# A change to a kernel

A Trainium2 kernel in raw Bass. Each change is traced through the code before it is run; then its result is given, and at the end why.

## The inputs

From the reference program:

~~~python
D_MODEL = 1024
BATCH = 1
SEQ = 256
DEPTH = 2
CHUNK = 64
N_A_LAYERS = max(1, DEPTH // 2)
N_B_LAYERS = DEPTH - N_A_LAYERS
N_HEADS = 16
HEAD_DIM = D_MODEL // N_HEADS
Q_BLOCK = 128
CONV_K = 31
N_EXPERTS = 16
N_GROUPS = 4
EXPERTS_PER_GROUP = N_EXPERTS // N_GROUPS
TOP_K = 2
D_EXPERT = D_MODEL
MOE_BLOCK = 256
ALPHA = (2.0 * DEPTH) ** 0.25
BETA = (8.0 * DEPTH) ** -0.25
LN_EPS = 1e-5
kernel_name = "yoco_conformer_fox_grouped_moe_deepnorm"
_drawn_inputs = setup_inputs
def setup_inputs(seed: int = 0) -> dict:
    key = jax.random.key(seed)
    ks = jax.random.split(key, 32)
    D, H, F, E = D_MODEL, N_HEADS, D_EXPERT, N_EXPERTS
    f32 = jnp.float32
    def nrm(i, shape, scale):
        return jax.random.normal(ks[i], shape, f32) * scale
    w_kvf = jnp.concatenate([
        nrm(20, (D, D), D ** -0.5),
        nrm(21, (D, D), BETA * D ** -0.5),
        nrm(22, (D, H), 0.1 * D ** -0.5)], axis=1)
    return {
        "x": nrm(0, (BATCH, SEQ, D), 1.0),
        "c": nrm(1, (BATCH, D), 1.0),
        "w_ada": nrm(2, (DEPTH, D, 6 * D), 0.1 * D ** -0.5),
        "b_ada": nrm(3, (DEPTH, 6 * D), 0.01),
        "ln_mix_g": 1.0 + nrm(4, (DEPTH, D), 0.02),
        "ln_mix_b": nrm(5, (DEPTH, D), 0.02),
        "ln_ffn_g": 1.0 + nrm(6, (DEPTH, D), 0.02),
        "ln_ffn_b": nrm(7, (DEPTH, D), 0.02),
        "w_pw1": nrm(8, (N_A_LAYERS, D, 2 * D), D ** -0.5),
        "b_pw1": nrm(9, (N_A_LAYERS, 2 * D), 0.01),
        "w_dw": nrm(10, (N_A_LAYERS, CONV_K, 1, D), CONV_K ** -0.5),
        "b_dw": nrm(11, (N_A_LAYERS, D), 0.01),
        "conv_ln_g": 1.0 + nrm(12, (N_A_LAYERS, D), 0.02),
        "conv_ln_b": nrm(13, (N_A_LAYERS, D), 0.02),
        "w_pw2": nrm(14, (N_A_LAYERS, D, D), BETA * D ** -0.5),
        "b_pw2": nrm(15, (N_A_LAYERS, D), 0.01),
        "w_ada_kv": nrm(16, (D, 2 * D), 0.1 * D ** -0.5),
        "b_ada_kv": nrm(17, (2 * D,), 0.01),
        "w_kvf": w_kvf,
        "b_f": 1.0 + 4.0 * jax.random.uniform(ks[23], (H,), f32),
        "w_q": nrm(24, (N_B_LAYERS, D, D), D ** -0.5),
        "w_o": nrm(25, (N_B_LAYERS, D, D), BETA * D ** -0.5),
        "router_w": nrm(26, (D, E), D ** -0.5),
        "router_b": nrm(27, (E,), 0.01),
        "w_gate": nrm(28, (DEPTH, E, D, F), D ** -0.5),
        "w_up": nrm(29, (DEPTH, E, D, F), D ** -0.5),
        "w_down": nrm(30, (DEPTH, E, F, D), BETA * F ** -0.5),
    }
def setup_inputs(seed=0):
    import zlib
    import numpy as np
    out = dict(_drawn_inputs(seed))
    spreads = {}
    factors = {'b_pw1': 3.617, 'conv_ln_g': 3.615, 'b_ada_kv': 4.046}
    for name, (base, spread) in spreads.items():
        noise = np.random.default_rng([zlib.crc32(name.encode()), seed]).standard_normal(out[name].shape)
        drawn = base * np.exp(spread * noise) if base else spread * noise
        out[name] = __import__('jax').numpy.asarray(drawn.astype(out[name].dtype))
    for name, factor in factors.items():
        out[name] = (out[name] * factor).astype(out[name].dtype)
    return out
~~~

## The kernel

This version passes the check below. Parts that the changes do not touch are left out, as marked.

~~~python
import collections
import math
from contextlib import ExitStack
import concourse.bass as bass
from concourse import mybir
F32 = mybir.dt.float32
I32 = mybir.dt.int32
ALU = mybir.AluOpType
ACT = mybir.ActivationFunctionType
AX = mybir.AxisListType
P = 128
BANK = 512
SLOTS = 32
STRIPS = 4
# ... lines 15 to 18 left out
def trunk_kernel(nc, x, c, w_ada, b_ada, ln_mix_g, ln_mix_b, ln_ffn_g, ln_ffn_b,
# ... lines 20 to 22 left out
    DEPTH, E, D, F = w_gate.shape
    SEQ = x.shape[1]
    TAPS = w_dw.shape[1]
    HEADS = b_f.shape[0]
    HD = D // HEADS
    GROUPS, PER = 4, 4
    TT = SEQ // P
    KD = D // P
    KH = KD // 2
    HALF = D // 2
    PAD = TAPS - 1
    ALPHA = (2.0 * DEPTH) ** 0.25
    assert (D, F, TT, HD, E, DEPTH) == (1024, 1024, 2, 64, GROUPS * PER, 2)
    QUART = D // STRIPS
    NC = QUART // P
    assert HALF == BANK and SLOTS * STRIPS == P
    ROW_KV, MOD_ROWS = 7, 8
    BIAS_ROW, BIAS_KV, NORM_ROW, ONE_ROW = 8, 40, 72, 96
    NORM_ROWS = (NORM_ROW, NORM_ROW + 32)
    ROW_BA, ROW_BB, ROW_BDW, ROW_LNG, ROW_LNB = range(TAPS, TAPS + 5)
# ... lines 43 to 45 left out
    ADA_G = 4
# ... lines 47 to 49 left out
    L_ADA0_G2 = L_ADA0_G1 + ADA_G
    L_PW2 = L_ADA0_G2 + ADA_G
    L_ADAKV = L_PW2 + 2
    L_MOE0 = L_ADAKV + ADA_G
    L_ADA1_G1 = L_MOE0 + 6 * E
    L_WK = L_ADA1_G1 + ADA_G
# ... lines 56 to 67 stand in the diff
        l = next((l for l, first in enumerate((L_MOE0, L_MOE1)) if first <= i < first + 6 * E), None)
        if l is not None and i == (L_MOE0, L_MOE1)[l] + RING:
# ... lines 70 to 77 left out
        earlier.append(None if i in opens else last_in.get(s))
# ... lines 79 to 82 left out
        if index in BY_VECTOR:
# ... lines 84 to 91 left out
    wide_ada = [[w_ada[l, :, g * 2048:(g + 1) * 2048].rearrange("(p j k) f -> j p k f", j=ADA_G, k=2)
                 for g in range(3)] for l in range(DEPTH)]
# ... lines 94 to 105 left out
    with ctx:
        def sb(name, shape, dt=F32):
            return ctx.enter_context(nc.sbuf_tensor(name, shape, dt))
        def sem(name):
            return ctx.enter_context(nc.semaphore(name))
# ... lines 111 to 113 left out
        xs = sb("xs", [P, TT, D])
        hs = sb("hs", [P, TT, D])
        work = sb("work", [P, 7168 + KD * SEQ])
        hT = work[:, 7168:7168 + KD * SEQ].rearrange("p (k t) -> p k t", k=KD)
        rows = sb("rows", [P, BANK])
# ... lines 119 to 124 left out
        ident = sb("ident", [P, P])
        before = sb("before", [P, P])
        upto = sb("upto", [P, P])
        ones = sb("ones", [P, P])
# ... lines 129 to 133 left out
        acol = sb("acol", [P, 4, 2, KD])
# ... lines 135 to 140 left out
        eps = sb("eps", [P, 1])
        negm = sb("negm", [P, TT])
        stats = sb("stats", [P, TT, STRIPS, 6])
        mv = sb("mv", [P, TT, 2])
        rstd = sb("rstd", [P, TT])
# ... lines 146 to 190 left out
        colrows = part(D)
        brow = part(D)
# ... lines 193 to 197 left out
        QT = part(KD * SEQ, to="p (k t) -> p k t", k=KD)
# ... lines 199 to 206 left out
        XT_all = xs[:, :, :].rearrange("p t d -> p (t d)")
        PAIRS = HEADS // 2
# ... lines 209 to 214 stand in the diff
        rmax, nmax, rsum, rinv = (part(2 * HEADS, to="p (i s) -> p i s", i=PAIRS) for _ in range(4))
        PRT = [hflat[:, 4 * 3 * P:5 * 3 * P], part(3 * P)]
        assert at[0] <= 7168 - SEQ
        PS = ctx.enter_context(nc.psum_tensor("PS", [P, 8, BANK], F32))
        B_GATE, B_UP, B_Y, B_M = 4, 5, 6, 7
        gate_ps, up_ps, X_ps, XT_ps = (PS[:, b, 0:QUART] for b in (4, 5, 6, 7))
        hhT_ps, y_ps, GWT_ps = (PS[:, b, QUART:2 * QUART] for b in (4, 7, 6))
        def sums(t, s):
            at = QUART * (STRIPS * t + s) if STRIPS == 2 else BANK * s + QUART * t
            return PS[:, at // BANK, at % BANK:at % BANK + QUART]
        landed = [[sem(f"landed{i}_{part}") for part in range(2)] for i in range(RING + EXTRA)]
        half_free = sem("half_free")
# ... lines 227 to 235 left out
        acc_g2_ready = sem("acc_g2_ready")
# ... lines 237 to 241 left out
        x_done = sem("x_done")
# ... lines 243 to 255 left out
        col_copied = sem("col_copied")
        acol_part = sem("acol_part")
        acol_ready = sem("acol_ready")
        shift_ready = sem("shift_ready")
        n_half = sem("n_half")
        XT_begun = sem("XT_begun")
        x_kept = sem("x_kept")
        ada_done = sem("ada_done")
        ada_added = sem("ada_added")
        spread = sem("spread")
        spread_used = sem("spread_used")
        h_ready = sem("h_ready")
        h_turned = sem("h_turned")
        gain_kept = sem("gain_kept")
        hT_by_act = sem("hT_by_act")
        hT_by_dve = sem("hT_by_dve")
# ... lines 272 to 280 left out
        csd_ready = sem("csd_ready")
# ... lines 282 to 288 stand in the diff
        parts_copied = sem("parts_copied")
# ... lines 290 to 326 left out
        sums_done = sem("sums_done")
        yb_copied = sem("yb_copied")
        g2_spread = sem("g2_spread")
        g2_kept = sem("g2_kept")
# ... lines 331 to 365 left out
        def by_chunk(a):
            return a.rearrange("s (h p k) -> s h k p", h=2, k=KH)
        def sums_chunks(t, h):
            tile = PS[:, 2 * h:2 * h + 2, QUART * t:QUART * (t + 1)]
            return tile.rearrange("s b (p k) -> s b p k", k=KH)
        def hs_chunks(t, h):
            tile = hs[:, t, h * HALF:(h + 1) * HALF]
            return tile.rearrange("s (k b p) -> s b p k", b=2, k=KH)
        def chunks(tile, t):
            return tile[:, t, :].rearrange("s (h k p) -> s h k p", h=2, k=KH)
# ... lines 376 to 383 left out
        OF_FFN0, OF_KV, OF_Q, OF_FFN1 = range(4)
# ... lines 385 to 388 left out
        def _(sp):
# ... lines 390 to 405 left out
            def load_wide(index, w):
                for j in range(ADA_G):
                    load(index + j, w[j])
# ... lines 409 to 424 left out
            load_wide(L_ADA1_G1, wide_ada[1][1])
            load_pair(L_WK, wk_h)
# ... lines 427 to 434 stand in the diff
            pool.memset(rows[:, :], 0.0).then_inc(rows_zeroed, 1)
            pool.wait_ge(rows_zeroed, 1)
            pool.memset(rows[ONE_ROW:ONE_ROW + 1, :], 1.0).then_inc(rows_zeroed, 1)
            pool.wait_ge(rows_zeroed, 2)
            pool.memset(ident[:, :], 0.0).then_inc(consts, 1)
# ... lines 440 to 442 left out
            pool.memset(ones[:, :], 1.0).then_inc(consts, 1)
# ... lines 444 to 522 left out
        def _(act):
# ... lines 524 to 536 left out
            for r, w in ((0, w_dw[0, 0:16, 0, :]), (16, w_dw[0, 16:TAPS, 0, :]), (ROW_BA, b_pw1.rearrange("o (r d) -> (o r) d", r=2)), (ROW_BDW, b_dw),
                         (ROW_LNG, conv_ln_g), (ROW_LNB, conv_ln_b)):
                act.dma_start(colrows[r:r + w.shape[0], :], w).then_inc(colrows_in, 16)
            for r in range(4):
                act.dma_start(brow[32 * r:32 * r + 1, :], b_pw2).then_inc(brow_in, 16)
# ... lines 542 to 547 stand in the diff
                for b in (0, 2):
                    act.wait_ge(h_turned, 4 * turned[0] + b + 1)
                    for k in (2 * b, 2 * b + 1):
                        last = act.activation(hT[:, k, :], PS[:, b, (k % 2) * SEQ:(k % 2 + 1) * SEQ], ACT.Identity,
                                              bias=shift[:, k:k + 1], scale=scale[:, k:k + 1])
                    last.then_inc(hT_by_act, 1)
                turned[0] += 1
            cols = [0]
# ... lines 556 to 596 stand in the diff
                act.wait_ge(logits_parted, 2 * l + 1)
                act.activation(parts[:, 0, :], PS[:, B_GATE, 0:SEQ], ACT.Copy).then_inc(parts_kept, 1)
# ... lines 599 to 602 left out
                def take_x(n):
                    act.wait_ge(X_summed, n + l)
                    act.activation(Xg, X_ps, ACT.Copy).then_inc(X_copied, 1)
# ... lines 606 to 698 left out
            act.activation(crstd, PS[:, 6, 0:SEQ], ACT.Sqrt, scale=1.0 / D, bias=eps[:, 0:1]).then_inc(csd_ready, 1)
            for k in range(KD):
# ... lines 701 to 710 stand in the diff
                act.activation(KT[:, 2 * b:2 * b + 2, :], PS[:, b, :].rearrange("p (k t) -> p k t", k=2),
                               ACT.Copy).then_inc(k_copied, 1)
            copy_cols(1, 4, 5)
            for kk in range(2):
                act.wait_ge(f_parted, kk + 1)
                act.activation(fparts[:, kk, :], PS[:, 2 + kk, 0:SEQ], ACT.Copy).then_inc(f_kept, 1)
# ... lines 717 to 746 left out
            for i in range(PAIRS + 2):
# ... lines 748 to 751 left out
                if i >= 2:
# ... lines 753 to 765 stand in the diff
            act.wait_ge(out_done, 16 * TT)
        @block.tensor
        def _(pe):
            def quarter(index, k, n):
                return slot(index).rearrange("p (k f) -> p k f", k=n)[:, k, :]
            def arrived(index, part):
                pe.wait_ge(landed[home[index]][part], due[index])
            owed = [0]
            def behind(ins):
                if owed[0]:
                    ins.then_inc(half_free, owed[0])
                    owed[0] = 0
            adas = [0]
            def bias_rows(index, bank):
                pe.wait_ge(rows_in, ROWS)
                pe.wait_ge(ada_added, adas[0])
                adas[0] += 1
                l, g = {L_ADA0_G0: (0, 0), L_ADA0_G1: (0, 1), L_ADA0_G2: (0, 2), L_ADA1_G0: (1, 0), L_ADA1_G1: (1, 1),
                        L_ADA1_G2: (1, 2), L_ADAKV: (None, None)}[index]
                for q in range(4):
                    row = BIAS_KV + q if l is None else BIAS_ROW + 12 * l + 4 * g + q
                    of_one = q >= 2 if l is None else 2 * g + q // 2 in (1, 2, 4, 5)
                    from_row = (row_or_one if of_one else ident)[:, row:row + 1].to_broadcast([P, 32])
                    last = pe.matmul(PS[32 * q:32 * q + 32, bank, :], from_row, rows[:, :], start=(index in BY_VECTOR),
                                     stop=False, tile_position=(0, 32 * q), skip_group_check=True)
            def ada_load(index, j, bank):
                if j == (ADA_G - 1 if index == L_ADAKV else 2):
                    bias_rows(index, bank)
                for kk in range(2):
                    k = 2 * j + kk
                    arrived(index + j, kk)
                    for q in range(4):
                        last = pe.matmul(PS[32 * q:32 * q + 32, bank, :], cact[:, k:k + 1].to_broadcast([P, 32]),
                                         quarter(index + j, kk, 2)[:, q * BANK:(q + 1) * BANK],
                                         start=(k == 0), stop=(k == KD - 1), tile_position=(0, 32 * q),
                                         skip_group_check=True)
                        if kk == q == 0:
                            behind(last)
                if j < ADA_G - 1:
                    last.then_inc(half_free, 1)
                else:
                    last.then_inc(ada_done, 1)
                    owed[0] = 1
            def ada(index, bank):
                for j in range(ADA_G):
                    ada_load(index, j, bank)
            spreads = [0]
            def spread_row(row, bank):
# ... lines 814 to 822 left out
                last.then_inc(spread, 1)
                spreads[0] += 1
            def spread_g2(l):
                for q in range(STRIPS):
                    s, first, row = 2 + q // 2, QUART * (q % 2), 32 * (2 + q // 2) + 3 * l + 3
                    last = pe.matmul(PS[32 * q:32 * q + 32, (7, 6)[l], BANK - QUART:BANK],
                                     ident[32 * s:32 * s + 32, row:row + 1].to_broadcast([32, 32]),
# ... lines 830 to 841 stand in the diff
            def spread_mod(l, v, bank):
                spread_row(lambda i: 32 * (2 * (v % 2) + i) + 1 + 3 * l + v // 2, bank)
            def spread_ln(n, l, bank):
                spread_row(lambda i: NORM_ROWS[i] + 2 * n + l, bank)
            hs_turned = [0]
            def turn_h(chunk, norms=None):
                for t in range(TT):
                    if norms is not None:
                        of_sums = norms % 2 == 0
                        pe.wait_ge(h_ready, TT * (norms - 1) + (TT if of_sums else t + 1))
                        pe.wait_ge(n_half, TT * (norms - 1) + (TT if of_sums else t + 1))
                    for k in range(KD):
                        last = pe.transpose(PS[:, k // 2, (k % 2) * SEQ + t * P:(k % 2) * SEQ + (t + 1) * P],
                                            chunk(t, k), ident[:, :])
# ... lines 856 to 861 stand in the diff
                by = (hT_by_act, hT_by_dve)[k // 2 % 2]
                pe.wait_ge(by, 2 * hs_turned[0] - 1 + k // KH)
# ... lines 864 to 866 left out
            def project(index, banks, done, chunk_ready=None, moving=hT, between=None, begun=False):
                for h in range(2):
                    if h == 1 and between is not None:
                        between()
                    for kk in range(KH):
                        k = KH * h + kk
                        if kk % 2 == 0:
                            arrived(index + h, kk // 2)
                        if chunk_ready is not None:
                            pe.wait_ge(chunk_ready, k + 1)
                        for t in range(TT):
                            for q in range(2):
                                last = pe.matmul(PS[:, banks + 2 * t + q, :], moving[:, k, t * P:(t + 1) * P],
                                                 quarter(index + h, kk, KH)[:, q * BANK:(q + 1) * BANK],
                                                 start=(k == 0 and not begun), stop=(k == KD - 1), skip_group_check=True)
                                if k == t == q == 0:
                                    behind(last)
                    if h == 0:
# ... lines 885 to 890 stand in the diff
                        k = KH * h + kk
                        if kk % 2 == 0:
                            arrived(index + h, kk // 2)
                        for f in range(KD):
                            last = pe.matmul(PS[:, banks + f // 2, (f % 2) * SEQ:(f % 2 + 1) * SEQ],
                                             quarter(index + h, kk, KH)[:, f * P:(f + 1) * P], hT[:, k, :],
                                             start=(k == 0 and f % 2 == 0), stop=(k == KD - 1),
                                             skip_group_check=True)
# ... lines 899 to 906 left out
            def moe(index, l):
# ... lines 908 to 925 left out
                def residual():
                    pe.wait_ge(rT_ready, 2 * (l + 1))
                    for t in range(TT):
                        for k in range(KD):
                            for half in range(2):
                                of = slice(64 * half, 64 * half + 64)
                                bank, at = 2 * (k // KH) + half, QUART * t + k % KH
                                pe.matmul(PS[:, bank, at:at + QUART - 3:KH], rT[of, k, t * P:(t + 1) * P], ident[of, of],
# ... lines 934 to 946 stand in the diff
                        for q in range(STRIPS):
                            last = pe.matmul(X_ps[SLOTS * q:SLOTS * (q + 1), :], G[:, t, :],
                                             hs[:, t, q * QUART:(q + 1) * QUART], start=(t == 0),
                                             stop=(t == TT - 1), tile_position=(0, SLOTS * q),
                                             skip_group_check=True)
# ... lines 952 to 1032 left out
                turn_x(pe.snap(n_pe) + 1)
                for e in range(E):
# ... lines 1035 to 1041 stand in the diff
                            hidden_of(pe.snap(n_pe) + 1, index + 6 * e)
                            pe.reg_add(n_pe, n_pe, 1)
# ... lines 1044 to 1070 left out
            for j in range(1, ADA_G):
                if j == ADA_G - 1:
                    pe.wait_ge(colrows_in, COLROWS)
                    for k in range(KD):
                        last = pe.transpose(PS[:, 6, k * 40:k * 40 + NROWS], colrows[0:NROWS, k * P:(k + 1) * P],
                                            ident[0:NROWS, 0:NROWS])
# ... lines 1077 to 1083 stand in the diff
                    for q in range(4):
                        for s in range(4):
                            of_shift = colv[:, :, s:TAPS:4]
                            last = pe.matmul(PS[32 * s:32 * s + 32, 7, 64 * q:64 * (q + 1)].rearrange("p (k m) -> p k m", k=KD)[:, :, 0:of_shift.shape[2]],
                                             ident[:, 32 * q:32 * q + 32], of_shift, start=True, stop=True,
                                             tile_position=(0, 32 * s), skip_group_check=True)
# ... lines 1090 to 1156 left out
            last.then_inc(mean_done, 1)
            pe.wait_ge(brow_in, 16 * 4)
# ... lines 1159 to 1165 stand in the diff
                last = pe.matmul(PS[:, 6, 0:SEQ], ones[:, :], hflat[:, k * SEQ:(k + 1) * SEQ],
                                 start=(k == 0), stop=(k == KD - 1))
# ... lines 1168 to 1188 stand in the diff
            turn_n(2)
            ada_load(L_ADA1_G1, ADA_G - 1, 6)
            all_h_there()
            def ffn_rows():
                pe.wait_ge(ada_added, 5)
                spread_ln(2, 0, 6)
                spread_ln(3, 0, 4)
            def sum_acc():
# ... lines 1197 to 1202 left out
                last.then_inc(ada_done, 1)
            project_T(L_WK, 0, k_done, between=(ffn_rows,))
# ... lines 1205 to 1211 stand in the diff
                                     hT[:, 2 * q + kk, :], start=True, stop=True, tile_position=(0, 32 * q),
                                     skip_group_check=True)
# ... lines 1214 to 1282 left out
            def weigh(i):
# ... lines 1284 to 1287 left out
                for k in range(TT):
                    for r in range(2):
                        h = 2 * i + r
                        last = pe.matmul(PS[HD * r:HD * r + HD, i % 2, k * P:SEQ], V[:, k, h * HD:(h + 1) * HD],
                                         PRT[r][:, 2 * k * P:(2 + k) * P], start=(k == 0), stop=True,
                                         tile_position=(0, HD * r), skip_group_check=True)
                last.then_inc(o_done, 1)
            for i in range(PAIRS + 2):
# ... lines 1296 to 1300 left out
                    turn_probs(i - 1)
# ... lines 1302 to 1314 stand in the diff
        @block.vector
        def _(dve):
            chain = [0]
            def link(ins):
# ... lines 1319 to 1325 stand in the diff
                for b in (1, 3):
                    dve.wait_ge(h_turned, 4 * turned[0] + b + 1)
                    for k in (2 * b, 2 * b + 1):
                        last = dve.tensor_scalar(hT[:, k, :], PS[:, b, (k % 2) * SEQ:(k % 2 + 1) * SEQ],
# ... lines 1330 to 1335 stand in the diff
                if adas[0] > 1:
# ... lines 1337 to 1343 stand in the diff
                    if k % 2 == 0:
# ... lines 1345 to 1347 left out
                    for h in range(2):
# ... lines 1349 to 1355 left out
                        if k == KD - 1:
                            last.then_inc(done, 1)
# ... lines 1358 to 1360 left out
                        else:
# ... lines 1362 to 1368 stand in the diff
                spreads[0] += 1
                return PS[:, b:b + 2, :].rearrange("p b n -> p (b n)")
            def with_row(bank, dst, src, op, done=None):
                row = spread_banks(bank)
                for t in range(TT):
                    last = dve.tensor_tensor(dst(t), src(t), row if done is not None else by_chunk(row), op)
                    if done is not None:
                        last.then_inc(done, 1)
                if done is None:
                    last.then_inc(spread_used, 1)
                    dve.wait_ge(spread_used, spreads[0])
            def keep_x(banks):
# ... lines 1381 to 1427 stand in the diff
                spreads[0] += 1
# ... lines 1429 to 1444 left out
            def moe(l):
# ... lines 1446 to 1468 left out
                wins(r_gr[:, :, :], r_gs[:, :, :], TT, ALU.min)
# ... lines 1470 to 1477 stand in the diff
                link(dve.tensor_reduce(r_n[:, :], r_over[:, :, :], AX.X, ALU.add))
# ... lines 1479 to 1489 left out
                dve.tensor_reduce(place[0][:, :], r_pos[:, :, :], AX.X, ALU.max).then_inc(counted, 1)
# ... lines 1491 to 1496 stand in the diff
                    for t in range(TT):
# ... lines 1498 to 1614 left out
            for step, f, *taps in DVE_STEPS:
# ... lines 1616 to 1644 left out
                for i in range(count):
                    for fc, j0 in zip(f, first):
# ... lines 1647 to 1651 left out
                        else:
                            dve.wait_ge(dchain, tap_done[fc])
                            ins = dve.scalar_tensor_tensor(out=CV[:, fc, :], in0=U[:, fc, j:j + SEQ],
# ... lines 1655 to 1665 left out
            for k in range(KD):
                dve.scalar_tensor_tensor(out=CV[:, k, :], in0=PS[:, 7, 0:SEQ], scalar=-1.0 / D, in1=CV[:, k, :],
                                         op0=ALU.mult, op1=ALU.add).then_inc(cen_ready, 1)
            dve.wait_ge(cen_ready, KD)
            dve.wait_ge(csd_ready, 1)
            link(dve.reciprocal(crstd, crstd))
# ... lines 1672 to 1682 stand in the diff
            lane_sums(L_ADA1_G0, acc, acc_ready)
            add_ada(4, 0)
            for t in range(TT):
                for q in range(2):
                    dve.wait_ge(v_done, 1)
                    dve.tensor_copy(V[:, t, q * BANK:(q + 1) * BANK], PS[:, 4 + 2 * t + q, :]).then_inc(v_copied, 1)
# ... lines 1689 to 1726 left out
            for i in range(PAIRS + 1):
                if i < PAIRS:
                    row_max(i)
# ... lines 1730 to 1739 stand in the diff
        "router_w", "router_b", "w_gate", "w_up", "w_down"]
# ... lines 1741 to 1756 left out
~~~

## The check

Each version is built for the chip and then run in the instruction-level simulator with its race detector on. The run must end, and the outputs must be finite and agree with the reference within bounds. A version can fail by a data race, a semaphore race, a deadlock, NaN or inf, wrong values, a read of memory that it has not written, or a refusal by the build. The simulator fills memory that was never written with NaN and refuses most reads of bytes that still belong to an earlier tile.

## Change 1, to the kernel above

~~~diff
--- before.py
+++ after.py
@@ -56,12 +56,12 @@
     L_WV = L_WK + 2
     L_ADA1_G0 = L_WV + 2
     L_WQ = L_ADA1_G0 + ADA_G
-    L_WO = L_WQ + 2
-    L_ADA1_G2 = L_WO + 2
-    L_MOE1 = L_ADA1_G2 + ADA_G
+    L_ADA1_G2 = L_WQ + 2
+    L_WO = L_ADA1_G2 + ADA_G
+    L_MOE1 = L_WO + 2
     LOADS = L_MOE1 + 6 * E
     EXTRA = 1
-    BY_VECTOR = (*range(L_ADA0_G2, L_ADA0_G2 + ADA_G), *range(L_ADA1_G0, L_ADA1_G0 + ADA_G))
+    BY_VECTOR = [i for first in (L_ADA0_G2, L_ADA1_G0, L_ADA1_G2) for i in range(first, first + ADA_G)]
     home, earlier, due, opens = [], [], [], {}
     waiting, last_in, landings = collections.deque(range(RING)), {}, collections.Counter()
     for i in range(LOADS):
@@ -209,6 +209,11 @@
         PR = hflat[:, 0:4 * 3 * P].rearrange("p (b r n) -> p b r n", b=2, r=2)
         acc = QT.rearrange("p k t -> p (k t)")
         acc_g2 = work[:, 0:4 * BANK]
+        g1_row = colrows
+        def token_tiles(k):
+            return PS[:, k // KH * 2:k // KH * 2 + 2, k % KH * P:(k % KH + 1) * P]
+        def by_token_tile(a):
+            return a.rearrange("p (t n) -> p t n", t=TT)
         rT = xs[:, :, :].rearrange("p t d -> p (t d)").rearrange("p (k t) -> p k t", k=KD)
         at[0] = 3 * KD * SEQ
         ltok = part(TT * HEADS, to="p (t h) -> p t h", t=TT)
@@ -282,7 +287,6 @@
         cnorm_ready = sem("cnorm_ready")
         z_ready = sem("z_ready")
         y_ready = sem("y_ready")
-        y_read = sem("y_read")
         ln_var = sem("ln_var")
         ln_sd = sem("ln_sd")
         logits_parted = sem("logits_parted")
@@ -427,8 +431,8 @@
             load_pair(L_WV, wv_h)
             load_wide(L_ADA1_G0, wide_ada[1][0])
             load_pair(L_WQ, wq_h)
+            load_wide(L_ADA1_G2, wide_ada[1][2])
             load_pair(L_WO, wo_h)
-            load_wide(L_ADA1_G2, wide_ada[1][2])
             load_experts(L_MOE1, 1)
         @block.gpsimd
         def _(pool):
@@ -542,6 +546,15 @@
             act.wait_ge(c_acted, 1)
             act.activation(warm[:, :], cact[:, 0:1], ACT.Sigmoid)
             turned = [0]
+            def copy_hT_by_tile(of, ready):
+                act.wait_ge(acol_ready, ready)
+                act.wait_ge(h_turned, 4 * turned[0] + 3)
+                for k in range(KH):
+                    last = act.activation(by_token_tile(hT[:, k, :]), token_tiles(k), ACT.Identity,
+                                          bias=acol[:, of, 1, k:k + 1], scale=acol[:, of, 0, k:k + 1])
+                    if k % 2 == 1:
+                        last.then_inc(hT_by_act, 1)
+                turned[0] += 1
             def copy_hT(scale, shift, ready=None):
                 if ready is not None:
                     act.wait_ge(acol_ready, ready)
@@ -556,41 +569,41 @@
             def copy_cols(bank, first, end):
                 cols[0] += 1
                 act.wait_ge(col_done, cols[0])
-                n = end - first
                 act.activation(mcol[:, first:end, :, :].rearrange("p r v k -> p (r v k)").rearrange("p (r q j) -> p j q r", q=4, j=4),
-                               PS[:, bank, 0:16 * n].rearrange("p (j q r) -> p j q r", j=4, q=4), ACT.Copy).then_inc(col_copied, 1)
+                               PS[:, bank, :].rearrange("p (j q r) -> p j q r", j=4, q=4)[:, :, :, first:end],
+                               ACT.Copy).then_inc(col_copied, 1)
             def keep_g2(l):
                 act.wait_ge(g2_spread, l + 1)
                 act.activation(g2b, PS[:, (7, 6)[l], BANK - QUART:BANK], ACT.Copy).then_inc(g2_kept, 1)
-            norms = [0]
-            def layer_norm_root(*columns_of):
-                l, of_moe = divmod(norms[0] // TT, 2)
-                if not of_moe:
-                    act.wait_ge(y_ready, l + 1)
-                    for t in range(TT):
-                        act.activation(hs[:, t, :], PS[:, 2 * t:2 * t + 2, :].rearrange("p b n -> p (b n)"),
-                                       ACT.Copy).then_inc(y_read, 1)
+            norms, shifts = [0], [0]
+            def mixer_root(l, bank, first, end):
+                act.wait_ge(spread, (1, 4)[l])
+                act.activation(g1_row, PS[:, 4:6, :].rearrange("p b n -> p (b n)"), ACT.Copy).then_inc(spread_used, 1)
+                for t in range(TT):
+                    act.wait_ge(ln_var, norms[0] + 1)
+                    act.activation(rstd[:, t:t + 1], mv[:, t, 1:2], ACT.Sqrt, bias=eps[:, 0:1]).then_inc(ln_sd, 1)
+                    norms[0] += 1
+                    shifts[0] += 1
+                    act.wait_ge(shift_ready, shifts[0])
+                    act.activation(chunks(hs, t)[:, 1], by_chunk(xs[:, t, :])[:, 1], ACT.Identity, bias=negm[:, t:t + 1],
+                                   scale=rstd[:, t:t + 1]).then_inc(n_half, 1)
+                copy_cols(bank, first, end)
+                keep_g2(l)
+            def moe_root():
                 for t in range(TT):
                     act.wait_ge(ln_var, norms[0] + 1)
                     act.activation(rstd[:, t:t + 1], mv[:, t, 1:2], ACT.Sqrt, bias=eps[:, 0:1]).then_inc(ln_sd, 1)
                     norms[0] += 1
                 if norms[0] < 2 * TT * DEPTH:
-                    act.wait_ge(shift_ready, norms[0] // TT)
-                    if of_moe:
-                        for t in range(TT):
-                            act.activation(hs_chunks(t, 1), sums_chunks(t, 1), ACT.Identity, bias=negm[:, t:t + 1],
-                                           scale=rstd[:, t:t + 1]).then_inc(n_half, 1)
-                        return
+                    shifts[0] += 1
+                    act.wait_ge(shift_ready, shifts[0])
                     for t in range(TT):
-                        act.activation(chunks(hs, t)[:, 1], by_chunk(xs[:, t, :])[:, 1], ACT.Identity, bias=negm[:, t:t + 1],
+                        act.activation(hs_chunks(t, 1), sums_chunks(t, 1), ACT.Identity, bias=negm[:, t:t + 1],
                                        scale=rstd[:, t:t + 1]).then_inc(n_half, 1)
-                    copy_cols(*columns_of)
-                    if l == 0:
-                        keep_g2(0)
             def moe(l):
                 def residual_T(chunks_of, done):
                     for k in chunks_of:
-                        last = act.activation(rT[:, k, :], PS[:, k // 2, (k % 2) * SEQ:(k % 2 + 1) * SEQ], ACT.Identity,
+                        last = act.activation(by_token_tile(rT[:, k, :]), token_tiles(k), ACT.Identity,
                                               bias=rescol[:, 2 + l, k:k + 1], scale=rescol[:, l, k:k + 1])
                     last.then_inc(done, 1)
                 residual_T(range(2), rT_ready)
@@ -701,10 +714,10 @@
                 act.wait_ge(cnorm_ready, k + 1)
                 act.activation(hT[:, k, :], CV[:, k, :], ACT.Silu, bias=colv[:, k, ROW_LNB:ROW_LNB + 1],
                                scale=colv[:, k, ROW_LNG:ROW_LNG + 1]).then_inc(z_ready, 1)
-            layer_norm_root(7, 2, 4)
-            copy_hT(acol[:, OF_FFN0, 0, :], acol[:, OF_FFN0, 1, :], 1)
+            mixer_root(0, 5, 2, 4)
+            copy_hT_by_tile(OF_FFN0, 1)
             moe(0)
-            layer_norm_root()
+            moe_root()
             copy_hT(acol[:, OF_KV, 0, :], acol[:, OF_KV, 1, :], 2)
             for b in range(4):
                 act.wait_ge(k_done, 1)
@@ -753,13 +766,12 @@
                     take_o(i - 2)
                 if 1 <= i <= PAIRS:
                     take_pT(i - 1)
-            layer_norm_root(7, 5, 7)
-            copy_hT(acol[:, OF_FFN1, 0, :], acol[:, OF_FFN1, 1, :], 4)
-            keep_g2(1)
+            mixer_root(1, 5, 5, 7)
+            copy_hT_by_tile(OF_FFN1, 4)
             moe(1)
             act.wait_ge(spread, GAIN_SPREAD)
             act.activation(last_gain, PS[:, 6:8, :].rearrange("p b n -> p (b n)"), ACT.Copy).then_inc(gain_kept, 1)
-            layer_norm_root()
+            moe_root()
             for t in range(TT):
                 act.wait_ge(x_done, t + 1)
                 act.dma_start(out[0, t * P:(t + 1) * P, :], xs[:, t, :]).then_inc(out_done, 16)
@@ -830,12 +842,9 @@
                                      rows[32 * s:32 * s + 32, first:first + QUART], start=True, stop=True,
                                      tile_position=(32 * s, 32 * q), skip_group_check=True)
                 last.then_inc(g2_spread, 1)
-            def columns(bank, first, end):
-                n = end - first
+            def columns(bank):
                 for j in range(4):
-                    last = pe.matmul(PS[:, bank, 4 * n * j:4 * n * (j + 1)].rearrange("p (q r) -> p q r", q=4), rows[:, j:BANK:4],
-                                     ident[:, :].rearrange("p (q r) -> p q r", q=4)[:, :, first:end],
-                                     start=True, stop=True, skip_group_check=True)
+                    last = pe.transpose(PS[:, bank, P * j:P * (j + 1)], rows[:, j:BANK:4], ident[:, :])
                     if j == 0:
                         behind(last)
                 last.then_inc(col_done, 1)
@@ -856,6 +865,16 @@
                         if t == TT - 1 and k % 2 == 1:
                             last.then_inc(h_turned, 1)
                 hs_turned[0] += 1
+            def turn_by_tile(norms, t):
+                pe.wait_ge(h_ready, TT * (norms - 1) + t + 1)
+                pe.wait_ge(n_half, TT * (norms - 1) + t + 1)
+                for k in range(KD):
+                    last = pe.transpose(PS[:, k // KH * 2 + t, k % KH * P:(k % KH + 1) * P], hs[:, t, k * P:(k + 1) * P],
+                                        ident[:, :])
+                    if k % KH == KH - 1:
+                        last.then_inc(h_turned, 1)
+                if t == TT - 1:
+                    hs_turned[0] += 1
             def turn_n(norms):
                 turn_h(lambda t, k: hs[:, t, k * P:(k + 1) * P], norms)
             def h_there(k):
@@ -885,6 +904,42 @@
                         last.then_inc(half_free, 1)
                 last.then_inc(done, 1)
                 owed[0] = 1
+            def project_pieces(index, l, moving, chunk_ready=None, begun=False):
+                for t in range(TT):
+                    for q in range(2):
+                        for k in range(KD):
+                            h, kk = divmod(k, KH)
+                            if t == q == 0:
+                                if kk % 2 == 0:
+                                    arrived(index + h, kk // 2)
+                                if chunk_ready is not None:
+                                    pe.wait_ge(chunk_ready, k + 1)
+                            last = pe.matmul(PS[:, 2 * q + t, :], moving[:, k, t * P:(t + 1) * P],
+                                             quarter(index + h, kk, KH)[:, q * BANK:(q + 1) * BANK],
+                                             start=(k == 0 and not begun), stop=(k == KD - 1), skip_group_check=True)
+                            if k == t == q == 0:
+                                behind(last)
+                            if t == q == 1 and k == KH - 1:
+                                last.then_inc(half_free, 1)
+                        last.then_inc(y_ready, 1)
+                        if t == q == 0:
+                            pe.wait_ge(ada_added, (2, 6)[l])
+                            spread_mod(l, 2, 4)
+                owed[0] = 1
+            def close_mixer(index, l):
+                bias_rows(index, 7)
+                pe.wait_ge(acc_g2_ready, 2 * (l + 1))
+                for q in range(4):
+                    last = pe.matmul(PS[32 * q:32 * q + 32, 7, :], ones[:, 0:32], acc_g2[:, q * BANK:(q + 1) * BANK],
+                                     start=False, stop=True, tile_position=(0, 32 * q), skip_group_check=True)
+                    if q == 0:
+                        behind(last)
+                last.then_inc(ada_done, 1)
+                turn_by_tile(2 * l + 1, 0)
+                pe.wait_ge(ada_added, adas[0])
+                columns(5)
+                spread_g2(l)
+                turn_by_tile(2 * l + 1, 1)
             def project_T(index, banks, done, between=()):
                 for h in range(2):
                     for kk in range(KH):
@@ -934,13 +989,16 @@
                                           start=(t == 0 and k % KH == 0), stop=True, tile_position=(64 * half, 0),
                                           skip_group_check=True)
                 if l == 0:
-                    ada_load(L_ADAKV, ADA_G - 1, 6)
+                    ada_load(L_ADAKV, 1, 6)
                 pe.wait_ge(sel_ready, l + 1)
                 pe.matmul(PS[:, B_M, 0:E], ones[:, :], r_sel[:, 0, :], start=True, stop=False)
                 pe.matmul(PS[:, B_M, 0:E], ones[:, :], r_sel[:, 1, :], start=False, stop=True).then_inc(totals_done, 1)
                 pe.matmul(PS[:, B_UP, 0:E], before[:, :], r_sel[:, 0, :], start=True, stop=True)
                 pe.matmul(PS[:, B_UP, E:2 * E], ones[:, :], r_sel[:, 0, :], start=True, stop=False)
                 pe.matmul(PS[:, B_UP, E:2 * E], before[:, :], r_sel[:, 1, :], start=False, stop=True).then_inc(pos_done, 1)
+                if l == 0:
+                    for j in range(2, ADA_G):
+                        ada_load(L_ADAKV, j, 6)
                 def sum_x(n):
                     pe.wait_ge(G_built, n + l)
                     for t in range(TT):
@@ -1035,7 +1093,7 @@
                     blocks = pe.value_load(blocks_i[0:1, e:e + 1], min_val=1, max_val=MOST)
                     if e == 1 and l == 0:
                         pe.wait_ge(ada_added, 4)
-                        columns(B_UP, ROW_KV, ROW_KV + 1)
+                        columns(B_UP)
                         pe.wait_ge(col_copied, 3)
                     if e < E - 1:
                         with pe.Fori(0, blocks):
@@ -1077,7 +1135,7 @@
                     last.then_inc(cols_turned, 1)
                 ada_load(L_ADA0_G0, j, 4)
             pe.wait_ge(ada_added, 1)
-            columns(5, 1, 2)
+            columns(5)
             for f in range(KD):
                 if f == 2:
                     pe.wait_ge(cols_copied, 1)
@@ -1159,7 +1217,7 @@
             for t in range(TT):
                 for q in range(2):
                     r = 32 * (2 * t + q)
-                    pe.matmul(PS[:, 2 * t + q, :], ones[r:r + 1, :], brow[r:r + 1, q * BANK:(q + 1) * BANK],
+                    pe.matmul(PS[:, 2 * q + t, :], ones[r:r + 1, :], brow[r:r + 1, q * BANK:(q + 1) * BANK],
                               start=True, stop=False, skip_group_check=True)
             for k in range(KD):
                 pe.wait_ge(sq_ready, k + 1)
@@ -1168,21 +1226,9 @@
             last.then_inc(var_done, 1)
             for j in range(2, ADA_G):
                 ada_load(L_ADA0_G1, j, 4)
-            project(L_PW2, 0, y_ready, chunk_ready=z_ready, begun=True)
-            pe.wait_ge(ada_added, 2)
-            spread_mod(0, 2, 4)
-            bias_rows(L_ADA0_G2, 7)
-            pe.wait_ge(acc_g2_ready, 2)
-            for q in range(4):
-                last = pe.matmul(PS[32 * q:32 * q + 32, 7, :], ones[:, 0:32], acc_g2[:, q * BANK:(q + 1) * BANK],
-                                 start=False, stop=True, tile_position=(0, 32 * q), skip_group_check=True)
-            last.then_inc(ada_done, 1)
-            for j in range(ADA_G - 1):
-                ada_load(L_ADAKV, j, 6)
-            pe.wait_ge(ada_added, 3)
-            spread_g2(0)
-            columns(7, 2, 4)
-            turn_n(1)
+            project_pieces(L_PW2, 0, hT, chunk_ready=z_ready, begun=True)
+            close_mixer(L_ADA0_G2, 0)
+            ada_load(L_ADAKV, 0, 6)
             moe(L_MOE0, 0)
             for j in range(ADA_G - 1):
                 ada_load(L_ADA1_G1, j, 6)
@@ -1205,7 +1251,7 @@
             pe.wait_ge(spread_used, 3)
             project(L_WV, 4, v_done, between=sum_acc)
             pe.wait_ge(ada_added, 6)
-            columns(1, 4, 5)
+            columns(1)
             for kk in range(2):
                 for q in range(4):
                     last = pe.matmul(PS[32 * q:32 * q + 32, 2 + kk, 0:SEQ], wf[:, 2 * q:2 * q + 2, :].rearrange("p k e -> p (k e)"),
@@ -1302,13 +1348,8 @@
                 if i >= 2:
                     weigh(i - 2)
             pe.wait_ge(o_copied, PAIRS)
-            project(L_WO, 0, y_ready, moving=QT)
-            spread_mod(1, 2, 4)
-            ada(L_ADA1_G2, 6)
-            pe.wait_ge(ada_added, 7)
-            columns(7, 5, 7)
-            turn_n(3)
-            spread_g2(1)
+            project_pieces(L_WO, 1, QT)
+            close_mixer(L_ADA1_G2, 1)
             moe(L_MOE1, 1)
             spread_ln(2, 1, 6)
             spread_ln(3, 1, 4)
@@ -1319,7 +1360,7 @@
                 chain[0] += 1
                 ins.then_inc(dchain, 1)
                 dve.wait_ge(dchain, chain[0])
-            turned, adas, spreads, norms, ys = [0], [0], [0], [0], [0]
+            turned, adas, spreads, norms = [0], [0], [0], [0]
             def copy_hT(scale, shift, ready=None):
                 if ready is not None:
                     dve.wait_ge(acol_ready, ready)
@@ -1330,6 +1371,15 @@
                                                  scale[:, k:k + 1], shift[:, k:k + 1], ALU.mult, ALU.add)
                     last.then_inc(hT_by_dve, 1)
                 turned[0] += 1
+            def copy_hT_by_tile(of, ready):
+                dve.wait_ge(acol_ready, ready)
+                dve.wait_ge(h_turned, 4 * turned[0] + 4)
+                for k in range(KH, KD):
+                    last = dve.tensor_scalar(by_token_tile(hT[:, k, :]), token_tiles(k),
+                                             acol[:, of, 0, k:k + 1], acol[:, of, 1, k:k + 1], ALU.mult, ALU.add)
+                    if k % 2 == 1:
+                        last.then_inc(hT_by_dve, 1)
+                turned[0] += 1
             def add_ada(row, bank):
                 adas[0] += 1
                 dve.wait_ge(ada_done, adas[0])
@@ -1337,7 +1387,7 @@
                     dve.wait_ge(ada_added, adas[0] - 1)
                 dve.scalar_tensor_tensor(out=rows[:, :], in0=PS[:, bank, :], scalar=lane[:, row:row + 1],
                                          in1=rows[:, :], op0=ALU.mult, op1=ALU.add).then_inc(ada_added, 1)
-            def lane_sums(index, into, done):
+            def lane_sums(index, into, done, before_it=0):
                 freed = frees(index) - 1
                 made = [0, 0]
                 for k in range(KD):
@@ -1362,7 +1412,7 @@
                             chain[0] += 1
                             last.then_inc(dchain, 1)
                             made[h] = (dchain, chain[0])
-                dve.wait_ge(done, 2)
+                dve.wait_ge(done, before_it + 2)
                 dve.sem_inc(vector_free, 1)
             def spread_banks(b):
                 dve.wait_ge(spread, spreads[0] + 1)
@@ -1381,47 +1431,52 @@
                 x_of = lambda t: by_chunk(xs[:, t, :])
                 with_row(banks[0], x_of, lambda t: chunks(hs, t), ALU.mult)
                 with_row(banks[1], x_of, x_of, ALU.add)
-            def close_sublayer(ada_next=None, done=None):
-                l, of_moe = divmod(ys[0], 2)
-                ys[0] += 1
-                parts_of = STRIPS if of_moe else 2
-                if of_moe:
-                    dve.wait_ge(sums_done, STRIPS * (l + 1))
-                    for t in range(TT):
-                        for q in range(STRIPS):
-                            last = dve.bn_stats(stats[:, t, q, :], sums(t, q))
-                else:
-                    row = spread_banks(4)
-                    for t in range(TT):
-                        dve.wait_ge(y_read, TT * l + t + 1)
-                        last = dve.tensor_tensor(hs[:, t, :], hs[:, t, :], row, ALU.mult)
-                    last.then_inc(spread_used, 1)
-                    dve.wait_ge(spread_used, spreads[0])
-                    for t in range(TT):
-                        last = dve.scalar_tensor_tensor(out=xs[:, t, :], in0=xs[:, t, :], scalar=ALPHA, in1=hs[:, t, :],
-                                                        op0=ALU.mult, op1=ALU.add)
-                    link(last)
-                    for t in range(TT):
-                        for q in range(2):
-                            last = dve.bn_stats(stats[:, t, q, :], xs[:, t, q * BANK:(q + 1) * BANK])
+            def close_mixer(l, index, ada_next):
+                lane_sums(index, acc_g2, acc_g2_ready, 2 * l)
+                spreads[0] += 1
+                dve.wait_ge(spread_used, spreads[0])
+                def piece(t, q):
+                    of = slice(q * BANK, (q + 1) * BANK)
+                    dve.wait_ge(y_ready, 4 * l + 2 * t + q + 1)
+                    link(dve.tensor_tensor(hs[:, t, of], PS[:, 2 * q + t, :], g1_row[:, of], ALU.mult))
+                    link(dve.scalar_tensor_tensor(out=xs[:, t, of], in0=xs[:, t, of], scalar=ALPHA, in1=hs[:, t, of],
+                                                  op0=ALU.mult, op1=ALU.add))
+                    return dve.bn_stats(stats[:, t, q, :], xs[:, t, of])
+                def variance(t):
+                    dve.bn_aggr(mv[:, t, :], stats[:, t, 0:2, :].rearrange("p q s -> p (q s)")).then_inc(ln_var, 1)
+                def normalise(t):
+                    dve.wait_ge(ln_sd, norms[0] + t + 1)
+                    link(dve.reciprocal(rstd[:, t:t + 1], rstd[:, t:t + 1]))
+                    dve.scalar_tensor_tensor(out=negm[:, t:t + 1], in0=mv[:, t, 0:1], scalar=-1.0, in1=rstd[:, t:t + 1],
+                                             op0=ALU.mult, op1=ALU.mult).then_inc(shift_ready, 1)
+                    dve.tensor_scalar(chunks(hs, t)[:, 0], by_chunk(xs[:, t, :])[:, 0], mv[:, t, 0:1], rstd[:, t:t + 1],
+                                      ALU.subtract, ALU.mult).then_inc(h_ready, 1)
+                piece(0, 0)
+                link(piece(0, 1))
+                variance(0)
+                piece(1, 0)
+                normalise(0)
+                link(piece(1, 1))
+                variance(1)
+                add_ada(*ada_next)
+                normalise(1)
+                norms[0] += 2
+            def close_moe(l, done=None):
+                dve.wait_ge(sums_done, STRIPS * (l + 1))
+                for t in range(TT):
+                    for q in range(STRIPS):
+                        last = dve.bn_stats(stats[:, t, q, :], sums(t, q))
                 link(last)
                 for t in range(TT):
-                    dve.bn_aggr(mv[:, t, :], stats[:, t, 0:parts_of, :].rearrange("p q s -> p (q s)")).then_inc(ln_var, 1)
+                    dve.bn_aggr(mv[:, t, :], stats[:, t, :, :].rearrange("p q s -> p (q s)")).then_inc(ln_var, 1)
                 norms[0] += 2
-                if ada_next is not None:
-                    add_ada(*ada_next)
                 dve.wait_ge(ln_sd, norms[0])
                 link(dve.reciprocal(rstd[:, :], rstd[:, :]))
                 if done is None:
                     dve.scalar_tensor_tensor(out=negm[:, :], in0=mv[:, :, 0], scalar=-1.0, in1=rstd[:, :],
                                              op0=ALU.mult, op1=ALU.mult).then_inc(shift_ready, 1)
-                    if of_moe:
-                        for t in range(TT):
-                            dve.tensor_scalar(hs_chunks(t, 0), sums_chunks(t, 0), mv[:, t, 0:1], rstd[:, t:t + 1],
-                                              ALU.subtract, ALU.mult).then_inc(h_ready, 1)
-                        return
                     for t in range(TT):
-                        dve.tensor_scalar(chunks(hs, t)[:, 0], by_chunk(xs[:, t, :])[:, 0], mv[:, t, 0:1], rstd[:, t:t + 1],
+                        dve.tensor_scalar(hs_chunks(t, 0), sums_chunks(t, 0), mv[:, t, 0:1], rstd[:, t:t + 1],
                                           ALU.subtract, ALU.mult).then_inc(h_ready, 1)
                     return
                 dve.wait_ge(gain_kept, 1)
@@ -1470,8 +1525,6 @@
                 gb = r_gr[:, :, :].rearrange("p t g -> p (t g)").unsqueeze(2).to_broadcast([P, 2 * GROUPS, PER])
                 dve.scalar_tensor_tensor(out=selg, in0=r_rk[:, :, :], scalar=PER - 1.0, in1=gb, op0=ALU.is_ge,
                                          op1=ALU.mult).then_inc(sel_ready, 1)
-                if l == 0:
-                    add_ada(ROW_KV, 6)
                 dve.wait_ge(totals_done, l + 1)
                 link(dve.tensor_tensor(r_over[:, :, :], PS[:, B_M, 0:E].unsqueeze(2).to_broadcast([P, E, SEQ // SLOTS]),
                                        limits[:, :].unsqueeze(1).to_broadcast([P, E, SEQ // SLOTS]), ALU.is_gt))
@@ -1491,6 +1544,8 @@
                 dve.tensor_reduce(place[1][:, :], r_pos[:, :, :], AX.X, ALU.add).then_inc(counted, 1)
                 dve.wait_ge(counted, COUNTED * l + 3)
                 dve.tensor_tensor(place[1][:, :], place[1][:, :], place[0][:, :], ALU.subtract).then_inc(counted, 1)
+                if l == 0:
+                    add_ada(ROW_KV, 6)
                 dve.wait_ge(counted, COUNTED * (l + 1))
                 dve.sem_inc(routed, 1)
                 def build_G(n):
@@ -1672,11 +1727,10 @@
             for k in range(KD):
                 dve.tensor_tensor(CV[:, k, :], CV[:, k, :], crstd, ALU.mult).then_inc(cnorm_ready, 1)
             add_ada(2, 4)
-            lane_sums(L_ADA0_G2, acc_g2, acc_g2_ready)
-            close_sublayer((3, 7))
-            copy_hT(acol[:, OF_FFN0, 0, :], acol[:, OF_FFN0, 1, :], 1)
+            close_mixer(0, L_ADA0_G2, (3, 7))
+            copy_hT_by_tile(OF_FFN0, 1)
             moe(0)
-            close_sublayer()
+            close_moe(0)
             copy_hT(acol[:, OF_KV, 0, :], acol[:, OF_KV, 1, :], 2)
             add_ada(5, 6)
             keep_x((6, 4))
@@ -1730,10 +1784,10 @@
                 if i >= 1:
                     shares(i - 1)
                     copy_pT(i - 1)
-            close_sublayer((6, 6))
-            copy_hT(acol[:, OF_FFN1, 0, :], acol[:, OF_FFN1, 1, :], 4)
+            close_mixer(1, L_ADA1_G2, (6, 7))
+            copy_hT_by_tile(OF_FFN1, 4)
             moe(1)
-            close_sublayer(done=x_done)
+            close_moe(1, x_done)
 _INS = ["x", "c", "w_ada", "b_ada", "ln_mix_g", "ln_mix_b", "ln_ffn_g", "ln_ffn_b",
         "w_pw1", "b_pw1", "w_dw", "b_dw", "conv_ln_g", "conv_ln_b", "w_pw2", "b_pw2",
         "w_ada_kv", "b_ada_kv", "w_kvf", "b_f", "w_q", "w_o",
~~~

### Trace

1. The hunks in order:
   - Load order: L_ADA1_G2 moves before L_WO and joins BY_VECTOR.
   - New names: `g1_row = colrows`, `token_tiles`, `by_token_tile`. `y_read` is removed.
   - SP load calls are reordered to match.
   - ACT: new `copy_hT_by_tile`, `copy_cols` over a full bank, `mixer_root`, `moe_root`, and `rT` read through `token_tiles`.
   - PE: `columns` becomes four transposes. New `turn_by_tile`, `project_pieces` (banks 2q+t), `close_mixer` (banks 7, 5). ADAKV loads are split around the routing matmuls.
   - DVE: new `copy_hT_by_tile`, `lane_sums(before_it)`, `close_mixer`, `close_moe`. `add_ada(ROW_KV, 6)` moves later.

2. Does `y_ready` balance? `project_pieces` increments it once per (t, q), so 4 per layer. DVE waits `4 * l + 2 * t + q + 1`: 1 to 4, then 5 to 8, in PE's order. It balances.

3. Could the g1 handshake deadlock? PE issues `spread_mod(l, 2, 4)` after piece (0,0). The spread count is 1 in layer 0, 3 after the two `spread_ln`, and 4 in layer 1, which matches `(1, 4)[l]`. ACT copies banks 4 and 5 and raises `spread_used`, and DVE waits `spreads[0]` = 1, then 4. The gating `ada_added` of 2 comes from `add_ada(2, 4)`, which precedes `lane_sums` on DVE. In layer 1 the sixth is `add_ada(4, 0)`, before attention. There is no cycle.

4. PSUM banks around the pieces: PE writes piece (t, q) to bank 2q+t, and the early bias matmul now uses the same bank. `turn_by_tile(.., 0)` writes banks 0 and 2 after `h_ready` for t=0, which follows DVE's reads of pieces (0,0) and (0,1). Tile 1 gets banks 1 and 3, after DVE has read them. `columns(5)` overwrites bank 5 after `h_ready`, which DVE reaches only through ACT's `spread_used`. No bank is shared early.

5. Counts of the norm semaphores. `ln_var` and `ln_sd` rise once per tile. `shift_ready` is now 2 for a mixer and 1 for the MoE; ACT's `shifts` gives 1, 2, 3, 4, 5, as DVE does. `h_ready` and `n_half` stay at 2 per norm: `TT * (norms - 1) + t + 1` is 1, 2 for norm 1 and 5, 6 for norm 3. DVE's `normalise(0)` waits only for ACT's root. Then `add_ada` waits for `ada_done`, which PE raises before the first turn. PE's `columns` waits `ada_added`, which needs no tile-1 turn. Nothing waits in a circle.

6. DVE operand order inside `piece`: the product into `hs`, the update of `xs` and each tile's last `bn_stats` are linked. The chained waits cover the earlier `bn_stats`. ACT reads the second half of `xs` after `ln_var` and `shift_ready`. `rstd` columns are separate bytes. Each instruction has at most one PSUM tensor input, which is legal.

7. `columns` fills 512 columns: output column P·j + m holds row m of `rows`, and ACT's view `p (j q r)` sliced `[:, :, :, first:end]` gives the old values. All of `rows` was memset. Four packed transposes accumulate nothing, which the Trainium skill's PSUM page names as safe.

8. `close_mixer` sums: `bias_rows(index, 7)` starts the group because both indices are in BY_VECTOR. `acc_g2_ready` is awaited at 2, then 4, and DVE's `before_it` is 0, then 2. The `ones` matmul carries start=False and closes the sum. `behind` releases the half owed by `project_pieces`, whose first half is released at t = q = 1, k = 3, after its last read. The counts hold.

9. ADAKV in bank 6: j=0 runs before `moe`, j=1 after `residual`, j=2 and 3 after `pos_done`. Does `X_ps`, also bank 6, interfere? `sum_x` waits `G_built`, and DVE runs `add_ada(ROW_KV, 6)` before `build_G`. The bank is read before reuse.

10. Is `hT` ready where it is read? ACT writes k = 0..3 from banks 0, 1 after the third `h_turned`; DVE writes k = 4..7 from banks 2, 3 after the fourth. Each raises its counter twice. But `h_there(k)` still picks `(hT_by_act, hT_by_dve)[k // 2 % 2]` and waits `2 * hs_turned[0] - 1 + k // KH`. For k = 2 it waits for DVE's first count, which now means k = 4, 5. A reader that waited for k = 0 and then k = 2 alone could read chunk 2 or 3 before ACT writes it: a race. If all k are awaited before the first read, both counters reach 2 and every chunk is covered. `all_h_there` exists for that, but its body and the waits at the head of `moe` are left out. `project_T` and the `wf` matmuls show no per-k wait. The suspicion stays open.

11. `residual_T(range(2))` reads banks 0 and 1, and DVE's copies read 2 and 3, so they do not collide. Later residual chunks follow ACT's wait on `logits_parted`.

12. Aliases: in layer 1 `g1_row` is written while later pieces still read QT, and `acc_g2` (columns 0 to 2047 of `work`) is written before `o_copied` is awaited on DVE. If `colrows` overlapped QT, or `acc_g2` overlapped V or QT, there would be a race. `part` and the offsets are left out. KT at column 0 would be safe, since DVE's last `copy_pT` follows the scores. This cannot be settled.

13. Ring: putting L_ADA1_G2 into BY_VECTOR lets `lane_sums` run on DVE without waiting for PE's L_WO projection, so freeing its slots needs no PE progress that depends on L_WO.

14. Weighing: all printed counts, banks and orders close. The riskiest printed item is the unchanged `h_there` mapping, harmless only if the router awaits every chunk first; next is the placement of `g1_row`. Neither is shown to fail by the printed lines, so a pass is somewhat more likely, and a data race is the failure to expect otherwise.

Verdict before the run: it passes the check (chance of passing: 60 in 100).

### Result

The version passed the check. It also gave the right result on a Trainium2 chip.

## Why change 1 passed

A near version failed with a data race:

~~~text
PsumBankConflict: PSUM bank conflict (core 0): PE WRITE(PS) and the earlier Activation READ(PS) both use PSUM bank 7, partitions 0-31, and nothing orders them: the earlier instruction is Activation instruction #86 and engine PE is only synchronized with Activation instructions through #85.
Prior Instruction I-1762 : ACT Activation wait:S[g2_spread]>=1 out=[dt.float32@work_set+4864:[[9216, 128], [1, 256]]] in=[dt.float32@PS_set+3840:[[4096, 128], [1, 256]], 0, 1, 0] func=ActivationFunctionType.Copy  update:S[g2_kept]++1
[cut]
~~~

From that version to this one:

~~~diff
--- before.py
+++ after.py
@@ -589,4 +589,5 @@
                                    scale=rstd[:, t:t + 1]).then_inc(n_half, 1)
                 copy_cols(bank, first, end)
+                keep_g2(l)
             def moe_root():
                 for t in range(TT):
@@ -716,5 +717,4 @@
             mixer_root(0, 5, 2, 4)
             copy_hT_by_tile(OF_FFN0, 1)
-            keep_g2(0)
             moe(0)
             moe_root()
@@ -769,5 +769,4 @@
             mixer_root(1, 5, 5, 7)
             copy_hT_by_tile(OF_FFN1, 4)
-            keep_g2(1)
             moe(1)
             act.wait_ge(spread, GAIN_SPREAD)
@@ -940,6 +939,6 @@
                 pe.wait_ge(ada_added, adas[0])
                 columns(5)
+                spread_g2(l)
                 turn_by_tile(2 * l + 1, 1)
-                spread_g2(l)
             def project_T(index, banks, done, between=()):
                 for h in range(2):
~~~

The place most easily broken is PSUM bank 7 after the mixer. In layer 0, `spread_g2` leaves its row at `PS[:, (7, 6)[l], BANK - QUART:BANK]`, and ACT copies it to `g2b` in `keep_g2`. PE then goes into `moe`, which uses bank 7 again (`B_M`, `y_ps` and `XT_ps`).

The near version put `keep_g2(0)` after `copy_hT_by_tile(OF_FFN0, 1)`. Its message names the ACT read: offset 3840 = 7·512 + 256, waiting `g2_spread>=1`, updating `g2_kept`. That is instruction #86. PE was ordered only through #85, likely the last hT copy, whose `hT_by_act` PE awaits. The PE write is not named; likely it is an early bank 7 matmul of `moe`.

Here `keep_g2(l)` stands inside `mixer_root`, before the hT copies. ACT's queue is strict FIFO, as the Trainium skill's tensor-engine page states, so PE's wait for hT covers the g2 copy too. `spread_g2(l)` moved ahead of `turn_by_tile(2 * l + 1, 1)`, so ACT's wait for it does not follow that turn; without that move, PE would still issue it, and no wait in a circle shows in the printed lines (not run).

The deciding rule comes from the message and the skill's PSUM page: two engines may not use one bank and quadrant unordered, even at other columns.

The trace in hindsight. The forecast was right. One clause of step 9 is false: `residual` is only defined above `ada_load(L_ADAKV, 1, 6)` in `moe`, so j=1 is issued before any call of it; its matmuls write banks 0 to 3, so the bank 6 argument does not rest on that clause. The near version's fault was never tested: step 4 covers banks 0 to 3 and 5, step 8 follows bank 7 only to the `ones` sum, and neither asks what orders ACT's `g2b` read of bank 7 against PE's next write there. Step 14's "orders close" therefore claims more than was traced. The recounts of `y_ready`, `spread`, `shift_ready` and `ada_added` hold.

Steps 10 and 12 stayed open on left-out lines: the router's waits and the offsets of `colrows`, QT and V. The pass shows that neither doubt is a fault in this version, without showing which line closes it. Step 11's claim about `logits_parted` and step 13's ring argument also rest on left-out lines.

To carry over. When a copy out of PSUM is moved among an engine's instructions, find the semaphore by which the next writer of that bank learns of it, and check that the copy stands before, not after, the instruction that raises it.
